# A change to a kernel

A Trainium2 kernel in raw Bass. Each change is traced through the code before it is run; then its result is given, and at the end why.

## The inputs

From the reference program:

~~~python
D_MODEL = 1024
BATCH = 1
SEQ = 256
DEPTH = 1
MEM_LEN = 256
W_A = D_MODEL
A_CONV = 3
W_B = D_MODEL
B_CONV = 31
X_HEADS = 4
X_HEAD_DIM = D_MODEL // X_HEADS
W_X = X_HEADS * X_HEAD_DIM
N_BRANCH = 3
N_IN = 3 * W_A + 2 * W_B + W_X + N_BRANCH * D_MODEL
SPLITS = [W_A, 2 * W_A, 3 * W_A, 3 * W_A + 2 * W_B, 3 * W_A + 2 * W_B + W_X]
N_GROUPS = 4
EXPERTS_PER_GROUP = 8
N_EXPERTS = N_GROUPS * EXPERTS_PER_GROUP
TOP_K_IN_GROUP = 2
D_FF_EXPERT = D_MODEL // 2
EPS = 1e-6
kernel_name = "hybrid_gated_conv_xattn_hmoe"
_drawn_inputs = setup_inputs
def setup_inputs(seed: int = 0) -> dict:
    key = jax.random.key(seed)
    ks = jax.random.split(key, 26)
    f32 = jnp.float32
    nrm = lambda k, shape, scale: jax.random.normal(k, shape, f32) * scale
    L, D = DEPTH, D_MODEL
    return {
        "x": nrm(ks[0], (BATCH, SEQ, D), 1.0),
        "mem": nrm(ks[1], (BATCH, MEM_LEN, D), 1.0),
        "mix_norm_g": 1.0 + nrm(ks[2], (L, D), 0.02),
        "mem_norm_g": 1.0 + nrm(ks[3], (L, D), 0.02),
        "w_in": nrm(ks[4], (L, D, N_IN), D ** -0.5),
        "b_gate": nrm(ks[5], (L, N_BRANCH * D), 0.02),
        "conv_a_w": nrm(ks[6], (L, A_CONV, W_A), A_CONV ** -0.5),
        "w_out_a": nrm(ks[7], (L, W_A, D), W_A ** -0.5),
        "b_glu": nrm(ks[8], (L, 2 * W_B), 0.02),
        "conv_b_w": nrm(ks[9], (L, B_CONV, W_B), B_CONV ** -0.5),
        "conv_b_b": nrm(ks[10], (L, W_B), 0.02),
        "ln_b_g": 1.0 + nrm(ks[11], (L, W_B), 0.02),
        "ln_b_b": nrm(ks[12], (L, W_B), 0.02),
        "w_out_b": nrm(ks[13], (L, W_B, D), W_B ** -0.5),
        "b_out_b": nrm(ks[14], (L, D), 0.02),
        "w_kv": nrm(ks[15], (L, D, 2 * W_X), D ** -0.5),
        "w_out_x": nrm(ks[16], (L, W_X, D), W_X ** -0.5),
        "w_o": nrm(ks[17], (L, D, D), D ** -0.5),
        "ffn_norm_g": 1.0 + nrm(ks[18], (L, D), 0.02),
        "w_group": nrm(ks[19], (L, D, N_GROUPS), D ** -0.5),
        "b_group": nrm(ks[20], (L, N_GROUPS), 0.01),
        "w_router": nrm(ks[21], (L, D, N_EXPERTS), D ** -0.5),
        "b_router": nrm(ks[22], (L, N_EXPERTS), 0.01),
        "w_gate_up": nrm(ks[23], (L, N_EXPERTS, D, 2 * D_FF_EXPERT), D ** -0.5),
        "w_down": nrm(ks[24], (L, N_EXPERTS, D_FF_EXPERT, D), D_FF_EXPERT ** -0.5),
        "final_norm_g": 1.0 + nrm(ks[25], (D,), 0.02),
    }
def setup_inputs(seed=0):
    import zlib
    import numpy as np
    out = dict(_drawn_inputs(seed))
    spreads = {}
    factors = {'mem_norm_g': 8.0,
     'b_gate': 5.542,
     'b_glu': 2.888,
     'conv_b_b': 2.955,
     'ln_b_g': 28.153,
     'ln_b_b': 24.594,
     'b_out_b': 19.254,
     'b_group': 50.04,
     'b_router': 36.1,
     'final_norm_g': 7.851,
     'ffn_norm_g': 6.869}
    for name, (base, spread) in spreads.items():
        noise = np.random.default_rng([zlib.crc32(name.encode()), seed]).standard_normal(out[name].shape)
        drawn = base * np.exp(spread * noise) if base else spread * noise
        out[name] = jnp.asarray(drawn.astype(out[name].dtype))
    for name, factor in factors.items():
        out[name] = (out[name] * factor).astype(out[name].dtype)
    return out
~~~

## The kernel

This version passes the check below. Parts that the changes do not touch are left out, as marked.

~~~python
import concourse.bass as bass
from concourse import mybir
from contextlib import ExitStack
D = 1024
T = 256
P = 128
KT = D // P
TT = T // P
HEADS = 4
HEAD_DIM = D // HEADS
TAPS_A = 3
TAPS_B = 31
GROUPS = 4
EPG = 8
E = GROUPS * EPG
FF = 512
EPS = 1e-6
SLOTS = 64
MAX_ROUNDS = T // SLOTS
PAIRS = E // 2
TURNS = PAIRS // 2
# ... lines 22 to 26 left out
CONV = 3
# ... lines 28 to 39 left out
for _name, _n in (("ident", P), ("ones", P), ("before", P), ("fold", SLOTS), ("slot_row", P), ("desc_g", GROUPS), ("desc_e", E)):
# ... lines 41 to 59 left out
RING = 6
# ... lines 61 to 67 left out
AX = mybir.AxisListType
def hybrid_moe_kernel(nc, x, mem, w_dense, w_experts, w_route, cols, rows, consts, out):
    ctx = ExitStack()
    with ctx:
# ... lines 72 to 89 left out
        xeT = at("xeT", A0, [2, KT, 2, 2 * SLOTS], r32)
# ... lines 91 to 103 left out
        hT = at("hT", B0, [4, 2, 2 * SLOTS], r32)
        y_hi = at("y_hi", B0 + 4 * KB, [D], r32)
        y_lo = [at("y_lo0", A0 + 28 * KB, [FF], r32), at("y_lo1", B0 + 30 * KB, [FF], r32)]
        last_hT = at("last_hT", A0, [4, 2, 2 * SLOTS], r32)
        last_y = at("last_y", A0 + 8 * KB, [2, D], r32)
        gu_sb = at("gu_sb", B0 + 24 * KB, [2 * FF])
        silu_sb = at("silu_sb", B0 + 28 * KB, [4, 2, SLOTS])
# ... lines 111 to 113 left out
        pick2 = at("pick2", S0, [2, TT, 3 * SLOTS], bf16)
        ident_bf = at("ident_bf", S0 + 2 * KB, [P], bf16)
        fold2 = at("fold2", S0 + 2 * KB + 256, [2, SLOTS])
# ... lines 117 to 134 left out
        rank_tab = at("rank_tab", S4, [TT, (MAX_ROUNDS + 1) * PAIRS, 2])
        S5 = S4 + 4 * TT * (MAX_ROUNDS + 1) * PAIRS * 2
        comb = at("comb", S5, [TT, PAIRS, WEIGHT_COLS], bf16)
        S6 = S5 + (2 * TT * PAIRS * WEIGHT_COLS + 63) // 64 * 64
        stat = at("stat", S6, [24])
        slot_sums = at("slot_sums", S6 + 96, [2, 3])
        loops = at("loops", S6 + 128, [2], i32)
        either_bf = at("either_bf", S6 + 192, [TT, PAIRS], bf16)
        before_bf = at("before_bf", S6 + 256, [P], bf16)
        ones_bf = at("ones_bf", S6 + 512, [P], bf16)
        ps = ctx.enter_context(nc.psum_tensor("ps", [P, 8, 512], f32))
        def c_(name):
            return cst[:, CST[name][0]:CST[name][1]]
        ident, ones, before, fold = c_("ident"), c_("ones"), c_("before"), c_("fold")
# ... lines 149 to 151 left out
        def sem(name):
            return ctx.enter_context(nc.semaphore(name))
        first_quarter_loaded, second_quarter_loaded, third_half_loaded = map(
            sem, ("first_quarter_loaded", "second_quarter_loaded", "third_half_loaded"))
        first_quarter_lo = sem("first_quarter_lo")
        raw_loaded = [sem(f"raw_loaded{s}") for s in range(RAW)]
        hi_made, lo_made, half_used = sem("hi_made"), sem("lo_made"), sem("half_used")
        bank_free = [sem(f"bank_free{b}") for b in range(RING)]
        mem_loaded, cst_loaded, col_loaded = map(sem, ("mem_loaded", "cst_loaded", "col_loaded"))
        wr_loaded, ffn_loaded, final_loaded, xagain_loaded = map(sem, ("wr_loaded", "ffn_loaded", "final_loaded", "xagain_loaded"))
        fill_ready = sem("fill_ready")
        x_tile_loaded = [sem("x_tile0_loaded"), sem("x_tile1_loaded")]
        sumsq, meansq, root, scaled, xT_turned, x_hi, x_lo = map(sem, ("sumsq", "meansq", "root", "scaled", "xT_turned", "x_hi", "x_lo"))
        memT_turned, mem_hi, mem_lo = map(sem, ("memT_turned", "mem_hi", "mem_lo"))
        glu_value, glu_gate, u_ready = map(sem, ("glu_value", "glu_gate", "u_ready"))
        a_value, a_cv, a_prod, a_hi, a_lo = map(sem, ("a_value", "a_cv", "a_prod", "a_hi", "a_lo"))
        gate_made, merged_a, merged_x, merged_all, merged_hi, merged_lo = map(
            sem, ("gate_made", "merged_a", "merged_x", "merged_all", "merged_hi", "merged_lo"))
        q_made, k_made, v_made = map(sem, ("q_made", "k_made", "v_made"))
        scored, score_max, exps, prob_made, probs_turned, probsT_made, attended, att_hi, att_lo = map(
            sem, ("scored", "score_max", "exps", "prob_made", "probs_turned", "probsT_made", "attended", "att_hi", "att_lo"))
        conv_step, ln_sum, ln_centred, ln_square, ln_sumsq, ln_var, ln_root, ln_scaled, b_silu, b_hi, b_lo = map(
            sem, ("conv_step", "ln_sum", "ln_centred", "ln_square", "ln_sumsq", "ln_var", "ln_root", "ln_scaled", "b_silu", "b_hi", "b_lo"))
        x2_made, z_made, z_part0, z_rest, z_part1, z_part2, zT_turned, zT_made, logits_done = map(
            sem, ("x2_made", "z_made", "z_part0", "z_rest", "z_part1", "z_part2", "zT_turned", "zT_made", "logits_done"))
        route_for_exp, route_exp, member_made, ranked, rank_made = map(
            sem, ("route_for_exp", "route_exp", "member_made", "ranked", "rank_made"))
        loops_made, comb_made = sem("loops_made"), sem("comb_made")
        first_again = sem("first_again")
        pick_made, put_made, gathered, xeT_hi, xeT_made = map(sem, ("pick_made", "put_made", "gathered", "xeT_hi", "xeT_made"))
        gate_out, up_out, slotted, slot_sums_made = map(sem, ("gate_out", "up_out", "slotted", "slot_sums_made"))
        fold2_made, gate_folded, up_folded = map(sem, ("fold2_made", "gate_folded", "up_folded"))
        silu_made, h_made, h_hi, h_lo = map(sem, ("silu_made", "h_made", "h_hi", "h_lo"))
        y_rest = sem("y_rest")
        rank_consts, rounds_made, first_gathered, first_xeT_hi, first_xeT_made = map(
            sem, ("rank_consts", "rounds_made", "first_gathered", "first_xeT_hi", "first_xeT_made"))
        y_hi_made, y_lo_made, combined = map(sem, ("y_hi_made", "y_lo_made", "combined"))
        sumsq3, out_made, stored = map(sem, ("sumsq3", "out_made", "stored"))
        last_hi, last_lo, last_down, weighed, last_rstd, out1_made = map(
            sem, ("last_hi", "last_lo", "last_down", "weighed", "last_rstd", "out1_made"))
        ident_made, w_o_done, inverses, pool_chain = map(sem, ("ident_made", "w_o_done", "inverses", "pool_chain"))
        dve_chain, warm_ready, warm_used = map(sem, ("dve_chain", "warm_ready", "warm_used"))
        ln_mean_made, ln_rstd_made, conv_summed, squares_summed = map(
            sem, ("ln_mean_made", "ln_rstd_made", "conv_summed", "squares_summed"))
# ... lines 196 to 220 left out
        for name, n in (("logit", NL), ("g_max", 0), ("m1", 0), ("m2", 0), ("low", 0), ("diff", 0), ("p_g", 0),
                        ("w1", 0), ("w2", 0), ("g_exp", GROUPS), ("g_hot", GROUPS), ("e_masked", E), ("e1", E),
                        ("e2", E), ("tmp", E), ("member", E), ("weight", E), ("scale", E), ("total", PAIRS)):
# ... lines 224 to 228 left out
        def wide(a, n):
            return a.rearrange("p (t o) -> p t o", o=1).to_broadcast([P, TT, n])
        def gathered_view():
            return ps[:, 6:8, :].rearrange("p a (c x s) -> p (a c) x s", x=2, s=SLOTS)
        FIRST_GATHER = ((0, 2, 4), (2, 4, 6), (4, 8, 7))
        def first_gathered_view(piece):
            c0, c1, bank = FIRST_GATHER[piece]
            return ps[:, bank, 0:(c1 - c0) * 2 * SLOTS].rearrange("p (c x s) -> p c x s", x=2, s=SLOTS)
        block = ctx.enter_context(nc.Block())
        @block.sync
        def _(sp):
# ... lines 240 to 243 left out
            for u in range(N_UNITS):
# ... lines 245 to 247 left out
                src, dst = w_dense[u], raw[:, slot, :]
                if u == 0:
                    sp.dma_start(dst[:, 0:HALF // 2], src[:, 0:HALF // 2]).then_inc(first_quarter_loaded, 16)
                    sp.dma_start(dst[:, HALF // 2:HALF], src[:, HALF // 2:HALF]).then_inc(second_quarter_loaded, 16)
                    sp.dma_start(dst[:, HALF:UNIT], src[:, HALF:UNIT]).then_inc(raw_loaded[slot], 16)
                elif u == 1:
                    sp.dma_start(dst[:, 0:HALF], src[:, 0:HALF]).then_inc(third_half_loaded, 16)
                    sp.dma_start(dst[:, HALF:UNIT], src[:, HALF:UNIT]).then_inc(raw_loaded[slot], 16)
                else:
                    sp.dma_start(dst, src).then_inc(raw_loaded[slot], 16)
# ... lines 258 to 281 left out
            with sp.Fori(1, TURNS) as j:
                turn_loads(j, j, j - 1)
            sp.wait_ge(loops_made, 1)
            last_turn = nc.sync.value_load(loops[0:1, 0:1], min_val=TURNS - 1, max_val=MAX_ROUNDS * TURNS - 1)
            with sp.If(last_turn > TURNS - 1):
                with sp.Fori(TURNS, last_turn + 1) as j:
                    turn_loads(j, j % TURNS, (j + (TURNS - 1)) % TURNS)
            for q in (4, 5):
                sp.wait_ge(lo_made, 2 * STEP * last_turn + lo_of(q + 6))
                load(expert_slot(q + 6), 1, TURNS - 1, q)
            sp.wait_ge(lo_made, 2 * STEP * last_turn + (DENSE + 18))
            sp.dma_start(raw[:, 0, 0:D], rows[1:2, :].to_broadcast([P, D])).then_inc(final_loaded, 16)
# ... lines 294 to 299 left out
        def _(pool):
# ... lines 301 to 306 left out
            def pool_link(ins):
                pool_steps[0] += 1
                ins.then_inc(pool_chain, 1)
                pool.wait_ge(pool_chain, pool_steps[0])
            w1, w2, diff, p_g = R["w1"], R["w2"], R["diff"], R["p_g"]
            def three_parts(values, columns, done):
                for k in range(2):
                    pool_link(nc.gpsimd.tensor_copy(columns(k), values))
                    pool_link(nc.gpsimd.tensor_tensor(values, values, columns(k), ALU.subtract))
# ... lines 316 to 318 left out
            pool.wait_ge(member_made, 1)
            pool_link(nc.gpsimd.tensor_tensor(scale, R["member"], wide(rstd_t, E), ALU.mult))
            scale_columns = comb[:, :, :, 3:9].rearrange("p t q (x k) -> p t x q k", x=2)
            three_parts(scale.rearrange("p t (x q) -> p t x q", x=2), lambda k: scale_columns[:, :, :, :, k], comb_made)
            pool.wait_ge(inverses, 2)
            pool_link(nc.gpsimd.tensor_tensor(w1, w1, p_g, ALU.mult))
            pool_link(nc.gpsimd.tensor_tensor(w1, w1, rstd_t, ALU.mult))
            pool_link(nc.gpsimd.tensor_tensor(w2, diff, w1, ALU.mult))
            pool_link(nc.gpsimd.tensor_tensor(weight, R["e1"], wide(w1, E), ALU.mult))
            pool_link(nc.gpsimd.tensor_tensor(R["tmp"], R["e2"], wide(w2, E), ALU.mult))
            pool_link(nc.gpsimd.tensor_tensor(weight, weight, R["tmp"], ALU.add))
            pool_link(nc.gpsimd.tensor_tensor(total, weight[:, :, 0:PAIRS], weight[:, :, PAIRS:E], ALU.add))
            three_parts(total, lambda k: comb[:, :, :, k], comb_made)
            for r in range(1, MAX_ROUNDS + 1):
                ins = nc.gpsimd.tensor_scalar(rank_tab[:, :, r * PAIRS:(r + 1) * PAIRS, :], rank_tab[:, :, 0:PAIRS, :],
                                              -float(SLOTS * r), None, ALU.add)
            ins.then_inc(rounds_made, 1)
        def stage_of(n):
            name = UNITS[n // 2][0]
            g = UNITS[n // 2][2] % D // 512
            return name, 2 * g + n % 2
        @block.scalar
        def _(act):
            def make_hi(N, slot, loaded, h):
                if N == 2:
                    act.wait_ge(third_half_loaded, 16)
# ... lines 345 to 420 left out
            def expert_xeT(i, par):
                act.wait_ge(gathered, i)
                nc.scalar.activation(xeT[:, par, :, :, 0:SLOTS], gathered_view(), ACT.Copy).then_inc(xeT_hi, 1)
# ... lines 424 to 447 left out
            def load_ffn_row():
                act.wait_ge(half_used, FIRST["w_o"])
                act.dma_start(ffn_row[:, :], rows[0:1, :].to_broadcast([P, D])).then_inc(ffn_loaded, 16)
# ... lines 451 to 464 left out
            for n in range(DENSE):
                name, q4 = stage_of(n)
                bank, b = ps[:, n % RING, :], n % RING
                two = slice(2 * q4, 2 * q4 + 2)
# ... lines 469 to 472 left out
                if name in ("glu_value", "glu_gate"):
                    dst = u_sb if name == "glu_value" else gate
                    fn = ACT.Identity if name == "glu_value" else ACT.Sigmoid
                    for k in range(2):
                        last = nc.scalar.activation(dst[:, 2 * q4 + k, :], bank[:, k * T:(k + 1) * T], fn,
# ... lines 478 to 494 left out
                elif name in ("a_value", "q", "k"):
                    dst, made = {"a_value": (a_mid, a_value), "q": (qT, q_made), "k": (kT, k_made)}[name]
                    nc.scalar.activation(dst[:, two, :].rearrange("p a b -> p (a b)"), bank, ACT.Copy).then_inc(made, 1)
# ... lines 498 to 545 left out
            for piece, (c0, c1, _) in enumerate(FIRST_GATHER):
                act.wait_ge(first_gathered, piece + 1)
                nc.scalar.activation(xeT[:, 0, c0:c1, :, 0:SLOTS], first_gathered_view(piece), ACT.Copy).then_inc(first_xeT_hi, 1)
            act.wait_ge(x2_made, 4)
            expert_hi(0, 0, 3)
            def first_slots_again(i, par):
                act.wait_ge(pick_made, i + 1)
                nc.scalar.activation(pick2[:, par, :, 2 * SLOTS:3 * SLOTS], pick2[:, par, :, 0:SLOTS],
# ... lines 554 to 561 left out
            def hT_hi(count, hT=hT):
                act.wait_ge(h_made, count)
                nc.scalar.activation(hT[:, :, :, 0:SLOTS], h_sb[:, :, :, :], ACT.Copy).then_inc(h_hi, 1)
# ... lines 565 to 569 left out
            def step(j, r, turn_before=None):
# ... lines 571 to 586 left out
                    if not isinstance(j, int):
                        y_out_lo(i - 1 if turn_before is None else 2 * turn_before + (r + 1))
                    more(4, 5)
                    act.wait_ge(half_used, used)
                    hT_hi(i)
                    more(6)
                more(7)
                act.wait_ge(half_used, used + 4)
                if not start:
                    act.wait_ge(gate_folded, i)
                nc.scalar.activation(gu_sb[:, 0:FF], G0, ACT.Copy).then_inc(gate_out, 1)
                if start:
                    act.wait_ge(comb_made, 2)
                    act.wait_ge(loops_made, 1)
                else:
                    more(8)
                if not last_pair:
                    expert_xeT(i + 1, (r + 1) % 2)
                    first_slots_again(i + 1, (r + 1) % 2)
                act.wait_ge(slotted, i + 1)
                nc.scalar.activation(put_parts[:, r, :], G0[:, 0:PUT_AT + T], ACT.Copy).then_inc(put_made, 1)
                if start:
                    more(8)
                    slot_folds(i, r)
                    more(9)
                else:
# ... lines 613 to 633 left out
            act.wait_ge(loops_made, 1)
            last_turn = nc.scalar.value_load(loops[0:1, 0:1], min_val=TURNS - 1, max_val=MAX_ROUNDS * TURNS - 1)
            turn_before = nc.scalar.value_load(loops[0:1, 1:2], min_val=TURNS - 2, max_val=MAX_ROUNDS * TURNS - 2)
# ... lines 637 to 675 left out
        def _(dve):
            chain = [0]
            def link(ins):
                chain[0] += 1
                ins.then_inc(dve_chain, 1)
                dve.wait_ge(dve_chain, chain[0])
# ... lines 682 to 691 left out
            def rstd(sums, mean, rooted, r):
                roots[0] += 1
                nc.vector.tensor_scalar(stat[:, mean:mean + 2], stat[:, sums:sums + 2], 1.0 / D, EPS,
                                        ALU.mult, ALU.add).then_inc(meansq, 1)
                dve.wait_ge(root, roots[0])
                link(nc.vector.reciprocal(stat[:, r:r + 2], stat[:, rooted:rooted + 2]))
            nc.vector.memset(stat[:, 23:24], 1.0).then_inc(warm_ready, 1)
            nc.vector.memset(fill_bf[:, :], 0.0).then_inc(fill_ready, 1)
            for t in range(TT):
                dve.wait_ge(sumsq, t + 1)
                roots[0] += 1
                nc.vector.tensor_scalar(stat[:, 4 + t:5 + t], stat[:, t:t + 1], 1.0 / D, EPS,
                                        ALU.mult, ALU.add).then_inc(meansq, 1)
                dve.wait_ge(root, roots[0])
                link(nc.vector.reciprocal(stat[:, 20 + t:21 + t], stat[:, 6 + t:7 + t]))
# ... lines 707 to 709 left out
            for quarter, ks in enumerate((slice(0, KT // 2), slice(KT // 2, KT))):
# ... lines 711 to 736 left out
            def softmax_max(h):
# ... lines 738 to 741 left out
                link(nc.vector.tensor_reduce(m, ps[:, 6 + h % 2, :].rearrange("p (t m) -> p t m", t=TT), AX.X,
                                             ALU.max, negate=True))
                nc.vector.tensor_scalar(m, m, HEAD_DIM ** -0.5, None, ALU.mult).then_inc(score_max, 1)
            def softmax_norm(h):
                dve.wait_ge(exps, 2 * h + 2)
                s = 16 + 2 * (h % 2)
                link(nc.vector.reciprocal(stat[:, s:s + 2], stat[:, s:s + 2]))
# ... lines 749 to 758 left out
            def conv_taps(count):
                for s in range(conv_done[0], min(conv_done[0] + count, TAPS_B * KT)):
                    shift, c = s // KT, s % KT
                    w = vec("conv_b", c, TAPS_B - 1 - shift)
                    if shift == 0:
                        dve.wait_ge(u_ready, c // 2 + 1)
                        nc.vector.tensor_scalar(conv[:, c, :], u_sb[:, c, :], w, vec("conv_b_b", c), ALU.mult,
                                                ALU.add).then_inc(conv_step, 1)
                    else:
                        dve.wait_ge(conv_step, s - KT + 1)
                        nc.vector.scalar_tensor_tensor(conv[:, c, shift:T], u_sb[:, c, 0:T - shift], w,
                                                       conv[:, c, shift:T], ALU.mult, ALU.add).then_inc(conv_step, 1)
# ... lines 771 to 775 left out
            def conv_sum():
                dve.wait_ge(conv_step, TAPS_B * KT)
                nc.vector.tensor_reduce(ln_rstd[:, :], over_tiles(conv[:, :, :]), AX.X, ALU.add).then_inc(conv_summed, 1)
            def square_sum():
                dve.wait_ge(ln_square, 2)
                dve.wait_ge(ln_centred, 2)
                nc.vector.tensor_reduce(ln_mean[:, :], over_tiles(u_sb[:, :, :]), AX.X, ALU.add).then_inc(squares_summed, 1)
# ... lines 783 to 789 left out
            def ln_variance():
                dve.wait_ge(ln_sumsq, 1)
                nc.vector.tensor_scalar(ln_rstd[:, :], ps[:, 7, 0:T], 1.0 / D, EPS, ALU.mult, ALU.add).then_inc(ln_var, 1)
# ... lines 793 to 836 left out
            for n in range(DENSE):
# ... lines 838 to 844 left out
                if name == "a_c":
# ... lines 846 to 852 left out
                    for shift in range(1, TAPS_A):
                        for c in (2 * q4, 2 * q4 + 1):
                            dve.wait_ge(a_cv, 2 * TAPS_A * q4 + 2 * (shift - 1) + c % 2 + 1)
                            nc.vector.scalar_tensor_tensor(gate[:, c, shift:T], a_mid[:, c, 0:T - shift],
                                                           vec("conv_a", c, TAPS_A - 1 - shift),
                                                           gate[:, c, shift:T], ALU.mult, ALU.add).then_inc(a_cv, 1)
# ... lines 859 to 868 left out
                elif name == "out_x":
                    dve.wait_ge(gate_made, 4 + q4 + 1)
                    link(nc.vector.tensor_tensor(part[:, :, :], bank2, gate[:, two, :], ALU.mult))
                    dve.sem_inc(bank_free[b], 1)
                    nc.vector.tensor_tensor(merged[:, two, :], merged[:, two, :], part[:, :, :], ALU.add).then_inc(merged_x, 1)
                    dve.wait_ge(merged_x, q4 + 1)
                elif name == "out_b":
                    dve.wait_ge(gate_made, 8 + q4 + 1)
                    for k in range(2):
                        c = 2 * q4 + k
                        link(nc.vector.scalar_tensor_tensor(part[:, k, :], bank2[:, k, :], vec("b_out", c),
                                                            gate[:, c, :], ALU.add, ALU.mult))
                    dve.sem_inc(bank_free[b], 1)
                    nc.vector.tensor_tensor(merged[:, two, :], merged[:, two, :], part[:, :, :], ALU.add).then_inc(merged_all, 1)
                elif name == "w_o" and n % 2 == 1:
# ... lines 884 to 886 left out
                    for t in range(TT):
# ... lines 888 to 898 left out
                        nc.vector.tensor_tensor(x2[:, t, 512 * g:512 * g + 512], ps[:, (n - 1 + t) % RING, :],
                                                x_again[:, t, 512 * g:512 * g + 512], ALU.add).then_inc(x2_made, 1)
# ... lines 901 to 930 left out
            link(nc.vector.tensor_reduce(stat[:, 8:10], stat[:, 0:4].rearrange("p (t g) -> p t g", g=2), AX.X, ALU.add))
            roots[0] += 1
            nc.vector.tensor_scalar(stat[:, 4:6], stat[:, 8:10], 1.0 / D, EPS, ALU.mult, ALU.add).then_inc(meansq, 1)
            z_third(0, 1)
            dve.wait_ge(root, roots[0])
            link(nc.vector.reciprocal(stat[:, 20:22], stat[:, 6:8]))
# ... lines 937 to 940 left out
            def first_hot(hot, values, top, desc):
                link(nc.vector.tensor_reduce(top, values, AX.X, ALU.max))
                nc.vector.scalar_tensor_tensor(hot[:, 0, :], values[:, 0, :], top[:, 0:1], desc, ALU.is_equal, ALU.mult)
                link(nc.vector.scalar_tensor_tensor(hot[:, 1, :], values[:, 1, :], top[:, 1:2], desc, ALU.is_equal,
                                                    ALU.mult))
                link(nc.vector.tensor_reduce(low, hot, AX.X, ALU.max))
# ... lines 947 to 949 left out
            nc.vector.scalar_tensor_tensor(logit[:, 0, :], ps[:, LOGIT_BANK[0], 0:NL], stat[:, 20:21], br, ALU.mult, ALU.add)
            link(nc.vector.scalar_tensor_tensor(logit[:, 1, :], ps[:, LOGIT_BANK[1], 0:NL], stat[:, 21:22], br, ALU.mult, ALU.add))
# ... lines 952 to 954 left out
            link(is_low(g_hot, 1, GROUPS))
            link(nc.vector.tensor_scalar(g_hot, g_hot, -1.0, BIG, ALU.add, ALU.mult))
            for t in range(TT):
                ins = nc.vector.tensor_tensor(e_masked[:, t, :].rearrange("p (g e) -> p g e", e=EPG),
                                              logit[:, t, GROUPS:NL].rearrange("p (g e) -> p g e", e=EPG),
                                              g_hot[:, t, :].rearrange("p (g o) -> p g o", o=1).to_broadcast([P, GROUPS, EPG]),
                                              ALU.add)
            link(ins)
            first_hot(e1, e_masked, m1, c_("desc_e"))
            is_low(e1, 0, E)
            link(is_low(e1, 1, E))
            link(nc.vector.scalar_tensor_tensor(e_masked, e1, -4.0 * BIG, e_masked, ALU.mult, ALU.add))
# ... lines 967 to 969 left out
            link(is_low(e2, 1, E))
            link(nc.vector.tensor_tensor(member, e1, e2, ALU.add))
            nc.vector.tensor_tensor(either_bf[:, :, :], member[:, :, 0:PAIRS], member[:, :, PAIRS:E], ALU.add).then_inc(member_made, 1)
            def xeT_lo(i, par):
                dve.wait_ge(xeT_hi, i)
                nc.vector.tensor_tensor(xeT[:, par, :, :, SLOTS:2 * SLOTS], gathered_view(),
                                        xeT[:, par, :, :, 0:SLOTS].bitcast(f32), ALU.subtract).then_inc(xeT_made, 1)
            def make_pick(par, q):
                slots = c_("slot_row")[:, 0:SLOTS].rearrange("p (t x s) -> p t x s", t=1, x=1).to_broadcast([P, TT, 2, SLOTS])
                of_slot = rank_tab[:, :, q, :].rearrange("p t o (x c) -> p t (o x) c", c=1).to_broadcast([P, TT, 2, SLOTS])
                both = pick2[:, par, :, 0:2 * SLOTS].rearrange("p t (x s) -> p t x s", s=SLOTS)
                nc.vector.tensor_tensor(both, slots, of_slot, ALU.is_equal).then_inc(pick_made, 1)
            dve.wait_ge(route_exp, 1)
            link(nc.vector.tensor_reduce(p_g, g_exp, AX.X, ALU.add))
            nc.vector.reciprocal(p_g, p_g).then_inc(inverses, 1)
            dve.wait_ge(ranked, 1)
            rk = ps[:, 5, 0:2 * PAIRS].rearrange("p (t e) -> p t e", e=PAIRS)
            for x, of in enumerate((member[:, :, 0:PAIRS], member[:, :, PAIRS:E])):
                ins = nc.vector.scalar_tensor_tensor(rank_tab[:, :, 0:PAIRS, x], rk, 1.0, of, ALU.add, ALU.mult)
            ins.then_inc(rank_made, 1)
            dve.wait_ge(rank_made, 1)
            make_pick(0, slice(0, 1))
            dve.wait_ge(route_exp, 2)
            link(nc.vector.tensor_scalar(w1, diff, 1.0, None, ALU.add))
            nc.vector.reciprocal(w1, w1).then_inc(inverses, 1)
            z_third(1, 0)
            z_third(1, 1)
            make_pick(1, slice(1, 2))
            def first_xeT_lo(piece):
                c0, c1, _ = FIRST_GATHER[piece]
                dve.wait_ge(first_xeT_hi, piece + 1)
                nc.vector.tensor_tensor(xeT[:, 0, c0:c1, :, SLOTS:2 * SLOTS], first_gathered_view(piece),
                                        xeT[:, 0, c0:c1, :, 0:SLOTS].bitcast(f32), ALU.subtract).then_inc(first_xeT_made, 1)
            for piece in range(3):
                first_xeT_lo(piece)
            expert_lo(0, 0, 2)
            expert_lo(0, 0, 3)
            link(nc.vector.tensor_reduce(stat[:, 12:13], ps[:, 5, 2 * PAIRS:3 * PAIRS], AX.X, ALU.max))
            link(nc.vector.tensor_scalar(stat[:, 13:14], stat[:, 12:13], float(SLOTS), float(TURNS), ALU.is_gt, ALU.mult))
            for r in range(2, MAX_ROUNDS):
                link(nc.vector.tensor_scalar(stat[:, 14:15], stat[:, 12:13], float(SLOTS * r), float(TURNS), ALU.is_gt, ALU.mult))
                link(nc.vector.tensor_tensor(stat[:, 13:14], stat[:, 13:14], stat[:, 14:15], ALU.add))
            nc.vector.tensor_scalar(loops[:, 1:2], stat[:, 13:14], float(TURNS - 2), None, ALU.add)
            nc.vector.tensor_scalar(loops[:, 0:1], stat[:, 13:14], float(TURNS - 1), None, ALU.add).then_inc(loops_made, 1)
            def slot_weights(i, par):
                dve.wait_ge(put_made, i + 1)
                nc.vector.tensor_reduce(slot_sums[:, par, :],
                                        put_parts[:, par, 0:WEIGHT_COLS].bitcast(f32).rearrange("p (v k) -> p v k", k=3),
                                        AX.X, ALU.add).then_inc(slot_sums_made, 1)
            def hT_lo(count, hT=hT):
                dve.wait_ge(h_made, count)
                dve.wait_ge(h_hi, count)
                nc.vector.tensor_tensor(hT[:, :, :, SLOTS:2 * SLOTS], h_sb[:, :, :, :], hT[:, :, :, 0:SLOTS].bitcast(f32),
                                        ALU.subtract).then_inc(h_lo, 1)
            def y_out_lo(g, bank, done):
                nc.vector.tensor_tensor(y_lo[g][:, :], bank, y_hi[:, g * 512:(g + 1) * 512].bitcast(f32),
                                        ALU.subtract).then_inc(done, 1)
            def step(j, r, last_turn_=False):
# ... lines 1028 to 1052 left out
                if not last_turn_:
                    dve.wait_ge(slotted, i + 1)
                    make_pick(r, slice(r + 2, r + 3) if first else bass.ds(2 * j + (r + 2), 1))
# ... lines 1056 to 1061 left out
                up = G1[:, 0:4 * SLOTS].rearrange("p (f o s) -> p f o s", o=1, s=SLOTS).to_broadcast([P, 4, 2, SLOTS])
# ... lines 1063 to 1070 left out
            dve.wait_ge(loops_made, 1)
            last_turn = nc.vector.value_load(loops[0:1, 0:1], min_val=TURNS - 1, max_val=MAX_ROUNDS * TURNS - 1)
# ... lines 1073 to 1079 left out
            for g in range(2):
                dve.wait_ge(last_hi, g + 1)
                half_row = slice(g * 512, (g + 1) * 512)
# ... lines 1083 to 1085 left out
            def weigh(t, g):
                half_row = slice(g * 512, (g + 1) * 512)
                dve.wait_ge(sumsq3, 2 * t + g + 1)
                nc.vector.tensor_tensor(x3[:, t, half_row], Y[2 * t + g], raw[:, 0, half_row], ALU.mult).then_inc(weighed, 1)
            def mean_square(t):
                dve.wait_ge(sumsq3, 2 * t + 2)
                link(nc.vector.tensor_reduce(stat[:, 8 + t:9 + t], stat[:, 2 * t:2 * t + 2], AX.X, ALU.add))
                nc.vector.tensor_scalar(stat[:, 4 + t:5 + t], stat[:, 8 + t:9 + t], 1.0 / D, EPS, ALU.mult, ALU.add).then_inc(meansq, 1)
# ... lines 1094 to 1109 left out
        def _(pe):
            mm = nc.tensor.matmul
            def fill(count):
                for _ in range(count):
                    mm(ps[:, 3, :], fill_bf[:, 0:P], fill_bf[:, :], start=True, stop=True)
# ... lines 1115 to 1135 left out
            def first_columns(N):
                w_hi, w_lo = conv_half(hi, N), conv_half(lo, N)
                def products(w, part_, k, start=False, stop=False):
                    for c in range(2):
                        last = mm(ps[:, N, c * T:(c + 1) * T], w[:, k, c * P:(c + 1) * P], inA[:, part_, k, :],
                                  start=(start and c == 0), stop=stop, skip_group_check=True)
                    return last
                if N == 0:
                    for quarter in range(2):
                        ks = range(quarter * KT // 2, (quarter + 1) * KT // 2)
                        pe.wait_ge(hi_made, quarter + 1)
                        for k in ks:
                            pe.wait_ge(x_hi, k + 1)
                            products(w_hi, 0, k, start=(k == 0))
                        pe.wait_ge((first_quarter_lo, lo_made)[quarter], 1)
                        for k in ks:
                            products(w_lo, 0, k)
                    for k in range(KT):
                        pe.wait_ge(x_lo, k + 1)
                        last = products(w_hi, 1, k, stop=(k == KT - 1))
                else:
                    pe.wait_ge(hi_made, N + 2)
                    for part_ in range(2):
                        for k in range(KT):
                            products(w_hi, part_, k, start=(part_ == 0 and k == 0))
                    pe.wait_ge(lo_made, N + 1)
                    for k in range(KT):
                        last = products(w_lo, 0, k, stop=(k == KT - 1))
                last.then_inc(half_used, 1)
            def columns(N, acts):
                w_hi, w_lo = conv_half(hi, N), conv_half(lo, N)
                for c in range(2):
                    dst = ps[:, N % RING, c * T:(c + 1) * T]
                    for k in range(KT):
                        mm(dst, w_hi[:, k, c * P:(c + 1) * P], acts[:, 0, k, :], start=(k == 0), stop=False)
                        mm(dst, w_hi[:, k, c * P:(c + 1) * P], acts[:, 1, k, :], start=False, stop=False)
                        last = mm(dst, w_lo[:, k, c * P:(c + 1) * P], acts[:, 0, k, :], start=False, stop=(k == KT - 1))
                last.then_inc(half_used, 1)
            def contraction(N, acts, tile_done=None):
                h = N % 2
                w_hi = hi[:, N % CONV, :].rearrange("p (k n) -> p k n", n=512)
                w_lo = lo[:, N % CONV, :].rearrange("p (k n) -> p k n", n=512)
                for t in range(TT):
                    dst = ps[:, (N - h + t) % RING, :]
                    for k in range(4):
                        tok = slice(t * P, (t + 1) * P)
                        first, end = h == 0 and k == 0, h == 1 and k == 3
                        mm(dst, acts[:, 0, 4 * h + k, tok], w_hi[:, k, :], start=first, stop=False, skip_group_check=True)
                        mm(dst, acts[:, 1, 4 * h + k, tok], w_hi[:, k, :], start=False, stop=False, skip_group_check=True)
                        last = mm(dst, acts[:, 0, 4 * h + k, tok], w_lo[:, k, :], start=False, stop=end, skip_group_check=True)
# ... lines 1186 to 1198 left out
            def scores(h):
# ... lines 1200 to 1205 left out
                for t in range(TT):
                    for c in range(2):
                        last = mm(ps[:, 6 + h % 2, t * T:(t + 1) * T], qT[:, 2 * h + c, t * P:(t + 1) * P],
# ... lines 1209 to 1221 left out
            def attend(h):
# ... lines 1223 to 1226 left out
                for c in range(2):
                    for m in range(TT):
                        last = mm(ps[:, 6 + h % 2, c * T:(c + 1) * T],
# ... lines 1230 to 1236 left out
            def channel_sum(bank, tile_sum, ready, done):
                pe.wait_ge(ready, 1)
                mm(ps[:, bank, 0:T], ones, tile_sum, start=True, stop=True).then_inc(done, 1)
            def logits(c0, c1):
# ... lines 1241 to 1244 left out
                for c in range(c0, c1):
                    pe.wait_ge(zT_made, c + 1)
                    for t in range(TT):
                        last = mm(ps[:, LOGIT_BANK[t], 0:GROUPS + E], zT[:, c, t * P:(t + 1) * P], wr[:, c, :],
                                  start=(c == 0), stop=(c == KT - 1), skip_group_check=True)
# ... lines 1250 to 1265 left out
            for N in range(2 * LOOPED, DENSE):
# ... lines 1267 to 1269 left out
                acts = inB if name in ("out_a", "k", "v", "out_x", "out_b") else inA
                pe.wait_ge(lo_made, N + 1)
                if name in K_SPLIT:
# ... lines 1273 to 1275 left out
                    if name == "w_o":
                        contraction(N, acts, w_o_done)
                    else:
                        contraction(N, acts)
                else:
                    pe.wait_ge(bank_free[N % RING], N // RING)
                    columns(N, acts)
# ... lines 1283 to 1288 left out
            def seed(b):
                g = b % 2
                mm(Y[b], ident, x2[:, b // 2, g * 512:(g + 1) * 512], start=True, stop=False,
                   skip_group_check=True)
# ... lines 1293 to 1296 left out
            mm(ps[:, 5, 0:PAIRS], before_bf[:, :], either_bf[:, 0, :], start=True, stop=True)
            mm(ps[:, 5, PAIRS:2 * PAIRS], ones_bf[:, :], either_bf[:, 0, :], start=True, stop=False)
            mm(ps[:, 5, PAIRS:2 * PAIRS], before_bf[:, :], either_bf[:, 1, :], start=False, stop=True)
            mm(ps[:, 5, 2 * PAIRS:3 * PAIRS], ones_bf[:, :], either_bf[:, 0, :], start=True, stop=False)
            mm(ps[:, 5, 2 * PAIRS:3 * PAIRS], ones_bf[:, :], either_bf[:, 1, :], start=False, stop=True).then_inc(ranked, 1)
            def first_gather(piece):
                c0, c1, bank = FIRST_GATHER[piece]
                for part_ in range(3):
                    pe.wait_ge((z_part0, z_part1, z_part2)[part_], TT if c1 <= 4 else 2 * TT)
                    for t in range(TT):
                        for c in range(c0, c1):
                            last = mm(ps[:, bank, (c - c0) * 2 * SLOTS:(c - c0 + 1) * 2 * SLOTS],
                                      z_parts[:, part_, t, c * P:(c + 1) * P], pick2[:, 0, t, 0:2 * SLOTS],
                                      start=(part_ == 0 and t == 0 and c == c0), stop=(part_ == 2 and t == TT - 1),
                                      skip_group_check=True)
                last.then_inc(first_gathered, 1)
            def gather(i, par, tiles=range(KT)):
                pe.wait_ge(pick_made, i + 1)
                for c in tiles:
                    dst = ps[:, 6 + c // 4, c % 4 * 2 * SLOTS:(c % 4 + 1) * 2 * SLOTS]
                    for k in range(3 * TT):
                        part_, t = k // TT, k % TT
                        last = mm(dst, z_parts[:, part_, t, c * P:(c + 1) * P],
                                  pick2[:, par, t, 0:2 * SLOTS],
                                  start=(k == 0 and c % 4 == 0), stop=(k == 3 * TT - 1), skip_group_check=True)
                if c == KT - 1:
                    last.then_inc(gathered, 1)
            def gate_or_up(j, at_half, k, par, pieces=()):
                N = DENSE + at_half + k
                pe.wait_ge(lo_made, 2 * STEP * j + (N + 1))
                dst = G0 if k < 4 else G1
                for kt in range(4):
                    if pieces:
                        pe.wait_ge(first_xeT_made, pieces[kt])
                    for w in (hi, lo):
                        last = mm(dst, xeT[:, par, 4 * (k % 2) + kt, k // 2 % 2, :], expert_half(w, N)[:, kt * 512:(kt + 1) * 512],
                                  start=(k % 4 == 0 and kt == 0 and w is hi),
                                  stop=(k % 4 == 3 and kt == 3 and w is lo), skip_group_check=True)
                last.then_inc(half_used, 1)
            def down(j, at_half, k, x, DN=DN):
                N = DENSE + at_half + k
                h = k % 2
                pe.wait_ge(lo_made, 2 * STEP * j + (N + 1))
                for kt in range(2):
                    for w in (hi, lo):
                        for g in range(2):
                            a = kt * D + g * 512
                            last = mm(DN[g], hT[:, 2 * h + kt, x, :], expert_half(w, N)[:, a:a + 512],
                                      start=(x == 0 and h == 0 and kt == 0 and w is hi),
                                      stop=(x == 1 and h == 1 and kt == 1 and w is lo), skip_group_check=True)
                last.then_inc(half_used, 1)
            def combine(par, tiles=range(TT)):
                for t in tiles:
                    for g in range(2):
                        for y in (y_hi[:, g * 512:(g + 1) * 512], y_lo[g][:, :]):
                            last = mm(Y[2 * t + g], put[:, par, t * P:(t + 1) * P], y,
                                      start=False, stop=False, skip_group_check=True)
                    last.then_inc(combined, 1)
            def y_remainder(count):
                pe.wait_ge(y_hi_made, count)
                for g in range(2):
                    last = mm(DN[g], minus_ident[:, :], y_hi[:, g * 512:(g + 1) * 512], start=False, stop=True,
                              skip_group_check=True)
                last.then_inc(y_rest, 1)
            pe.wait_ge(pick_made, 1)
            for piece in range(3):
                first_gather(piece)
            def step(j, r, q, turn_before=None):
# ... lines 1365 to 1379 left out
                if not first:
                    pe.wait_ge(put_made, pair_before)
                    pe.wait_ge(y_lo_made, 2 * pair_before)
                    combine(r, (0,))
                gate_or_up(j, at_half, 2, r)
                if not first:
                    combine(r, (1,))
                gate_or_up(j, at_half, 3, r)
                if not last_pair:
                    gather(i + 1, (r + 1) % 2, (0, 1, 2, 3))
                if not start:
                    pe.wait_ge(h_made, i)
                else:
                    pe.wait_ge(loops_made, 1)
                gate_or_up(j, at_half, 4, r)
                if not last_pair:
                    gather(i + 1, (r + 1) % 2, (4, 5, 6, 7))
                pe.wait_ge(gate_out, i + 1)
                pe.wait_ge(first_again, i + 1)
                def picked(t, x):
                    return pick2[:, r, t, x * SLOTS:(x + 2) * SLOTS]
                for t in range(TT):
                    if start and t == 0:
                        pe.wait_ge(comb_made, 2)
                        pe.wait_ge(ident_made, 1)
                    for x in range(2):
                        mm(G0[:, 0:WEIGHT_COLS], picked(t, x), comb[:, t, q, :].rearrange("p o k -> p (o k)"),
                           start=(t == 0 and x == 0), stop=(t == TT - 1 and x == 1), skip_group_check=True)
                for t in range(TT):
                    for x in range(2):
                        last = mm(G0[:, PUT_AT + t * P:PUT_AT + (t + 1) * P], picked(t, x), ident_bf[:, :],
                                  start=(x == 0), stop=(x == 1), skip_group_check=True)
# ... lines 1412 to 1417 left out
                for f in range(FF // P):
                    last = mm(G0[:, f * 2 * SLOTS:(f + 1) * 2 * SLOTS], gu_sb[:, f * P:(f + 1) * P],
                              fold2[:, :, :].rearrange("p x s -> p (x s)"), start=True, stop=True, skip_group_check=True)
                last.then_inc(gate_folded, 1)
                def fold_up():
                    pe.wait_ge(up_out, i + 1)
                    for f in range(FF // P):
                        last = mm(G1[:, f * SLOTS:(f + 1) * SLOTS], gu_sb[:, FF + f * P:FF + (f + 1) * P], fold,
                                  start=True, stop=True, skip_group_check=True)
                    last.then_inc(up_folded, 1)
                if not start:
                    if not last_pair:
                        pe.wait_ge(xeT_made, i + 1)
                    pe.wait_ge(h_lo, i)
                    down(j, at_half, 8, 0)
                    if last_pair:
                        fold_up()
                    down(j, at_half, 9, 0)
                    down(j, at_half, 10, 1)
                    down(j, at_half, 11, 1)
                if not last_pair:
                    fold_up()
            step(0, 0, slice(0, 1))
            step(0, 1, slice(1, 2))
            last_turn = nc.tensor.value_load(loops[0:1, 0:1], min_val=TURNS - 1, max_val=MAX_ROUNDS * TURNS - 1)
            turn_before = nc.tensor.value_load(loops[0:1, 1:2], min_val=TURNS - 2, max_val=MAX_ROUNDS * TURNS - 2)
            with pe.Fori(1, last_turn) as j:
                step(j, 0, bass.ds(j % TURNS * 2, 1))
                step(j, 1, bass.ds(j % TURNS * 2 + 1, 1))
            step(last_turn, 0, slice(PAIRS - 2, PAIRS - 1), turn_before)
            step(last_turn, 1, slice(PAIRS - 1, PAIRS), turn_before)
            def last_down_half(k, x):
                N = DENSE + 2 * STEP - 4 + k
                h = k % 2
                pe.wait_ge(lo_made, 2 * STEP * last_turn + (N + 1))
                for g in range(2):
                    for kt in range(2):
                        for w in (hi, lo):
                            a = kt * D + g * 512
                            last = mm((G0, G1)[g], last_hT[:, 2 * h + kt, x, :], expert_half(w, N)[:, a:a + 512],
                                      start=(k == 0 and kt == 0 and w is hi),
                                      stop=(k == 3 and kt == 1 and w is lo), skip_group_check=True)
# ... lines 1460 to 1475 left out
            for t in range(TT):
                for g in range(2):
                    pe.wait_ge(last_lo, g + 1)
                    for part_ in range(2):
                        last = mm(Y[2 * t + g], put[:, 1, t * P:(t + 1) * P], last_y[:, part_, g * 512:(g + 1) * 512],
                                  start=False, stop=False, skip_group_check=True)
                    last.then_inc(combined, 1)
def kernel(x, mem, mix_norm_g, mem_norm_g, w_in, b_gate, conv_a_w, w_out_a, b_glu,
# ... lines 1484 to 1496 left out
    put_const("fold", np.concatenate([np.eye(SLOTS), np.eye(SLOTS)]))
    put_const("slot_row", np.arange(P) % SLOTS + 1)
# ... lines 1499 to 1507 left out
    gate_up = np.asarray(w_gate_up[0]).reshape(2, PAIRS, KT, P, 2, FF).transpose(1, 4, 0, 3, 2, 5).reshape(PAIRS, 4, P, UNIT)
    down = np.asarray(w_down[0]).reshape(2, PAIRS, FF // P, P, D).transpose(1, 0, 3, 2, 4).reshape(PAIRS, 2, P, UNIT)
# ... lines 1510 to 1528 left out
~~~

## The check

Each version is built for the chip and then run in the instruction-level simulator with its race detector on. The run must end, and the outputs must be finite and agree with the reference within bounds. A version can fail by a data race, a semaphore race, a deadlock, NaN or inf, wrong values, a read of memory that it has not written, or a refusal by the build. The simulator fills memory that was never written with NaN and refuses most reads of bytes that still belong to an earlier tile.

## Change 1, to the kernel above

~~~diff
--- before.py
+++ after.py
@@ -1166,10 +1166,12 @@
                 w_hi, w_lo = conv_half(hi, N), conv_half(lo, N)
                 for c in range(2):
                     dst = ps[:, N % RING, c * T:(c + 1) * T]
+                    onto_both = dst.rearrange("p (o t) -> p o t", o=1).to_broadcast([P, 2, T])
                     for k in range(KT):
-                        mm(dst, w_hi[:, k, c * P:(c + 1) * P], acts[:, 0, k, :], start=(k == 0), stop=False)
-                        mm(dst, w_hi[:, k, c * P:(c + 1) * P], acts[:, 1, k, :], start=False, stop=False)
-                        last = mm(dst, w_lo[:, k, c * P:(c + 1) * P], acts[:, 0, k, :], start=False, stop=(k == KT - 1))
+                        mm(dst, w_lo[:, k, c * P:(c + 1) * P], acts[:, 0, k, :], start=(k == 0), stop=False,
+                           skip_group_check=True)
+                        last = mm(onto_both, w_hi[:, k, c * P:(c + 1) * P], acts[:, :, k, :], start=False,
+                                  stop=(k == KT - 1), skip_group_check=True)
                 last.then_inc(half_used, 1)
             def contraction(N, acts, tile_done=None):
                 h = N % 2
~~~

### Trace

1. The diff has one hunk, in `columns(N, acts)` on the tensor engine.
 - It adds `onto_both`, a view of `dst` (`ps[:, N % RING, c*T:(c+1)*T]`) shaped [128, 2, 256] with step 0 in the middle dimension.
 - The `w_lo` product comes first in each k and carries `start=(k == 0)`.
 - The two `w_hi` products become one matmul with moving operand `acts[:, :, k, :]` and output `onto_both`; it carries `stop` and is `last`.
 - Both calls gain `skip_group_check=True`. The semaphore touched is `half_used`, still one increment per call.

2. Algebra. Before, each k added hi·acts0, hi·acts1 and lo·acts0. After, it adds lo·acts0, then hi streamed over 512 moving columns: 256 of part 0, then 256 of part 1, both landing on the same 256 output columns. The same three products are summed, provided the repeated output accumulates. Only fp32 addition order differs.

3. Operand legality. The moving operand is 2 × 256 = 512 elements per partition, equal to the 128×512 limit. Part and token are element steps along the partition, while dim 0 steps partitions. The output counts 512 elements but addresses 256 fp32, or 1024 bytes. For c = 1 that is bytes 1024 to 2047 of the bank, still one bank. The stationary slice remains 128 × 128. No limit is crossed.

4. Start flag, c = 0, k = 0. Does the cleared bank leave the right bits? `w_lo` with start clears the bank's bits, overwrites columns 0..255 and sets their bits. The `w_hi` matmul follows with `start=False`, so every column it names already has its bit set, and it adds. Had start been on the doubled write, the second visit would have been in doubt; moving `w_lo` to the front removes that case.

5. c = 1, k = 0. Its start clears the whole 2 KiB bank's bits again, including columns 0..255. The c = 0 group ended at k = 7, and nothing later in this call adds to those columns. Data are kept and only bits are lost, so columns 0..255 survive. At k = 4 and k = 7 no start is set, and both matmuls add.

6. Doubled output. Could the second visit to a column use the value from before the first? The Trainium skill's PSUM page says that a matmul without the first flag adds where the bit is set, element by element. The TensorE page has moving columns enter one per cycle and emerge one per cycle. Column t of part 0 and column t of part 1 are 256 columns apart. On those statements the second add meets the first's sum. The warning against naming a destination twice concerns DMA, not matmul. The skill does not say explicitly that one matmul may name a PSUM element twice. If the whole destination were read once and written once, hi·acts0 would vanish and values would be badly wrong; no printed line shows such a rule.

7. Ready weights. `w_lo` is now read first. The caller has `pe.wait_ge(lo_made, N + 1)` ahead of the call, so the lo half is complete. `w_hi` was already read under the same guard, and its producer lies in omitted lines; this change moves no wait around it.

8. Ready activations. Formerly the second matmul of k = 0 read `acts[:, 1, 0, :]`, and by k = 7 all parts had been read. No wait stood between the matmuls of `columns`, so part 1 had to be ready before the call. The new k = 0 read of both parts touches the same bytes under the same waits. The lines that wait for the individual inputs are left out.

9. Bank reuse and completion. `pe.wait_ge(bank_free[N % RING], N // RING)` still precedes `columns`. For N = 12 the bank is 0 and the wait is 2. The last instruction is the c = 1, k = 7 `w_hi` matmul, carrying `half_used`. Matmuls complete in program order, so its increment covers all 32 matmuls, formerly 48. Counts at consumers are unchanged, and no instruction on another engine moves.

10. Group flags. Per c there is one start at k = 0 on `w_lo` and one stop at k = 7 on `w_hi`. The checker is skipped, as in `contraction` and `first_columns`. Stop has no effect on the bits.

11. Weighing. Races and deadlock find no opening, since no wait or increment is altered, and every operand fits its limits. The riskiest access is the step-0 output `onto_both`. It is supported by `start=False` after the bit-setting `w_lo` matmul and by element-by-element accumulation. The remaining risk is wrong values if repeated addresses are not summed, with a build refusal behind it. The forecast is a pass, held with moderate confidence.

Verdict before the run: it passes the check (chance of passing: 57 in 100).

### Result

The version was refused by the build.

~~~text
AssertionError: Matmult output 0 (ps): the access pattern [[4096, 128], [0, 2], [1, 256]] ([step, count] pairs, steps in elements) names some elements more than once. No semaphore wait can go between two writes of one instruction, and bass does not define which of them stays (an accumulating DMA loses additions). Name each element once, or split the instruction into several, each waiting for the one before to complete.
  line 1529, in kernel: hybrid_moe_kernel(nc, *args, out)
  line 1109, in hybrid_moe_kernel: @block.tensor
  line 1195, in _: columns(N, inA)
  line 1173, in columns: last = mm(onto_both, w_hi[:, k, c * P:(c + 1) * P], acts[:, :, k, :], start=False,
~~~

## Why change 1 failed

Another version passed the same check. Against the failing version (the hunks that bear on the fault; 6 others are left out):

~~~diff
--- before.py
+++ after.py
@@ -1166,12 +1170,10 @@
                 w_hi, w_lo = conv_half(hi, N), conv_half(lo, N)
                 for c in range(2):
                     dst = ps[:, N % RING, c * T:(c + 1) * T]
-                    onto_both = dst.rearrange("p (o t) -> p o t", o=1).to_broadcast([P, 2, T])
                     for k in range(KT):
-                        mm(dst, w_lo[:, k, c * P:(c + 1) * P], acts[:, 0, k, :], start=(k == 0), stop=False,
-                           skip_group_check=True)
-                        last = mm(onto_both, w_hi[:, k, c * P:(c + 1) * P], acts[:, :, k, :], start=False,
-                                  stop=(k == KT - 1), skip_group_check=True)
+                        mm(dst, w_hi[:, k, c * P:(c + 1) * P], acts[:, 0, k, :], start=(k == 0), stop=False)
+                        mm(dst, w_hi[:, k, c * P:(c + 1) * P], acts[:, 1, k, :], start=False, stop=False)
+                        last = mm(dst, w_lo[:, k, c * P:(c + 1) * P], acts[:, 0, k, :], start=False, stop=(k == KT - 1))
                 last.then_inc(half_used, 1)
             def contraction(N, acts, tile_done=None):
                 h = N % 2
~~~

The message states the rule: each element of an output access pattern may be named once, since no semaphore wait can go between two writes of one instruction.

The change breaks it with `onto_both = dst.rearrange("p (o t) -> p o t", o=1).to_broadcast([P, 2, T])`. `dst` is 256 fp32 columns in each of 128 partitions. The broadcast puts a step of 0 and a count of 2 in front of them, so the pattern is `[[4096, 128], [0, 2], [1, 256]]`. The 4096 is the row of `ps`, 8 × 512. Per partition the output names 512 elements but only 256 distinct ones, each twice.

The builder asserts at `last = mm(onto_both, ...)`, reached through `columns(N, inA)`. The `w_lo` matmul issued before it has the plain `dst` and is not the one blamed. `skip_group_check=True` did not prevent this refusal.

The repair deletes `onto_both` and restores three matmuls per k, each writing `dst` once, with `acts[:, 0, k, :]` and `acts[:, 1, k, :]` as separate moving operands. The repeated destination is gone, so the refusal is cured at its cause. The message, not a skill page, applies the rule to a matmul.

On a chip. The build refuses this version, so no program exists and nothing reaches a chip.

The trace in hindsight. Step 6 went wrong. It raised the right question, then said that "The warning against naming a destination twice concerns DMA, not matmul" and took element-by-element accumulation as enough. The Trainium skill's DMA page does limit its wording to a DMA, but the silence about a matmul was read as permission, and that decided the forecast. The reason given there, that no semaphore wait can go between two writes of one DMA, is the one that the message gives for any instruction, `mm(onto_both, ...)` included.

Step 3 had the numbers, 512 elements counted and 256 addressed, yet closed with "No limit is crossed" after looking only at sizes, the bank and which dimension steps partitions. The printed `to_broadcast([P, 2, T])` on an output shows the zero step directly; the kernel's other printed broadcasts are inputs. Step 11 repeats the error in "every operand fits its limits" and ranks a build refusal behind wrong values.

The counts in steps 9 and 10 hold: 32 matmuls in place of 48, and one start per c, so two per call.

To carry over. When a change makes a broadcast view the output of an instruction, compare the elements its pattern names with the distinct ones: a step of 0 with a count above 1 on an output is refused by the build, even for a matmul that is meant to accumulate.
